# A change to a kernel

A Trainium2 kernel in Tile for eight cores. Each change is traced through the code before it is run; then its result is given, and at the end why.

## The inputs

From the reference program:

~~~python
D_MODEL = 1024
BATCH = 1
SEQ = 512
DEPTH = 1
N_HEADS = 8
N_KV = 2
GQ = N_HEADS // N_KV
HD = 64
Q_WIDTH = N_HEADS * HD
KV_WIDTH = N_KV * HD
WINDOW = 128
BLK = 128
N_FGROUPS = 4
FG_DIM = 128
F_WIDTH = N_FGROUPS * FG_DIM
N_BUCKETS = 32
MAX_DIST = 128
D_FF = 2816
EPS = 1e-6
NEG = -1e30
IN_WIDTH = Q_WIDTH + 2 * KV_WIDTH + F_WIDTH + 2 * D_MODEL
kernel_name = "hybrid_window_gqa_fnet_gated_macaron"
_drawn_inputs = setup_float32
def setup_float32(seed: int = 0) -> dict:
    key = jax.random.key(0)
    ks = jax.random.split(key, 20)
    f32 = jnp.float32
    def w(k, shape, fan_in):
        return jax.random.normal(k, shape, f32) * (fan_in ** -0.5)
    def gain(k, shape):
        return 1.0 + 0.02 * jax.random.normal(k, shape, f32)
    return {
        "x": jax.random.normal(ks[0], (BATCH, SEQ, D_MODEL), f32),
        "g_ffn1": gain(ks[1], (DEPTH, D_MODEL)),
        "w_up1": w(ks[2], (DEPTH, D_MODEL, 2 * D_FF), D_MODEL),
        "w_down1": w(ks[3], (DEPTH, D_FF, D_MODEL), D_FF),
        "g_mix": gain(ks[4], (DEPTH, D_MODEL)),
        "w_in": w(ks[5], (DEPTH, D_MODEL, IN_WIDTH), D_MODEL),
        "b_gate": 0.01 * jax.random.normal(ks[6], (DEPTH, 2 * D_MODEL), f32),
        "sink": 0.5 * jax.random.normal(ks[7], (DEPTH, N_HEADS), f32),
        "rel_bias": 0.5 * jax.random.normal(ks[8], (N_BUCKETS, N_HEADS), f32),
        "w_branch_a": w(ks[9], (DEPTH, Q_WIDTH, D_MODEL), Q_WIDTH),
        "w_branch_b": w(ks[10], (DEPTH, F_WIDTH, D_MODEL), F_WIDTH),
        "w_out": w(ks[11], (DEPTH, D_MODEL, D_MODEL), D_MODEL),
        "g_ffn2": gain(ks[12], (DEPTH, D_MODEL)),
        "w_up2": w(ks[13], (DEPTH, D_MODEL, 2 * D_FF), D_MODEL),
        "w_down2": w(ks[14], (DEPTH, D_FF, D_MODEL), D_FF),
        "g_final": gain(ks[15], (D_MODEL,)),
    }
def setup_float32(seed=0):
    import zlib
    import numpy as np
    out = dict(_drawn_inputs(seed))
    spreads = {}
    factors = {'g_ffn1': 6.11,
     'g_mix': 7.208,
     'b_gate': 64.0,
     'sink': 8.0,
     'g_ffn2': 7.717,
     'g_final': 8.168}
    for name, (base, spread) in spreads.items():
        noise = np.random.default_rng([zlib.crc32(name.encode()), seed]).standard_normal(out[name].shape)
        drawn = base * np.exp(spread * noise) if base else spread * noise
        out[name] = __import__('jax').numpy.asarray(drawn.astype(out[name].dtype))
    for name, factor in factors.items():
        out[name] = (out[name] * factor).astype(out[name].dtype)
    return out
def setup_inputs():
    return {k: jnp.asarray(v).astype(jnp.bfloat16) for k, v in setup_float32(0).items()}
~~~

## The kernel

This version passes the check below.

~~~python
import numpy as np
import ml_dtypes
import concourse.bass as bass
import concourse.tile as tile
from concourse import mybir
BF = mybir.dt.bfloat16
F32 = mybir.dt.float32
F16 = mybir.dt.float16
I32 = mybir.dt.int32
MAGIC = float(0x5F3759DF - (1 << 22))
ACT = mybir.ActivationFunctionType
ALU = mybir.AluOpType
AX = mybir.AxisListType
ENG = mybir.EngineType
ALL = ("core_a", "core_b", "hbm")
EPS = 1e-6
HID = 352
UPW = 2 * HID
def input_shard_spec():
    return {
        "w_down1": (None, ALL, None),
        "w_down2": (None, ALL, None),
        "w_branch_a": (None, None, ALL),
        "w_branch_b": (None, None, ALL),
        "w_out": (None, ALL, None),
    }
def _constants():
    p = np.arange(128)
    ident = np.eye(128)
    ones = np.full((128, 128), 1.0 / 1024)
    sel = (p[:, None] % 16 == np.arange(16)[None, :]).astype(np.float64)
    ang = 2 * np.pi * np.outer(p, p) / 128
    cst = np.concatenate([ident, ones, 0.25 * sel, 0.5 * sel, np.cos(ang), np.sin(ang)], axis=1)
    s = np.arange(512)
    k1 = np.arange(257)
    k2 = np.arange(1, 256)
    a1 = 2 * np.pi * (np.outer(s, k1) % 512) / 512
    a2 = 2 * np.pi * (np.outer(s, k2) % 512) / 512
    dft = np.concatenate([np.cos(a1), np.sin(a2)], axis=1) / 256.0
    dft = dft.reshape(4, 128, 512).transpose(1, 0, 2).reshape(128, 2048)
    rel = np.arange(512) - 255
    n = np.abs(rel)
    half, max_exact = 16, 8
    n_safe = np.maximum(n, 1).astype(np.float32)
    large = max_exact + (np.log(n_safe / max_exact) / np.log(128 / max_exact) * (half - max_exact)).astype(np.int32)
    large = np.minimum(large, half - 1)
    bucket = (rel > 0).astype(np.int32) * half + np.where(n < max_exact, n, large)
    onehot = np.zeros((33, 512))
    for i in range(512):
        if n[i] <= 128:
            onehot[bucket[i], i] = 1.0
        else:
            onehot[32, i] = -1e30
    bf = lambda a: np.ascontiguousarray(a.astype(np.float32)).astype(ml_dtypes.bfloat16)
    return bf(cst), bf(dft), bf(onehot)
def kernel(tc, ins, outs):
    nc = tc.nc
    out = outs[0]
    cst_np, dft_np, oh_np = _constants()
    cst_d = nc.inline_tensor(cst_np, name="cst_tab")
    dft_d = nc.inline_tensor(dft_np, name="dft_tab")
    oh_d = nc.inline_tensor(oh_np, name="oh_tab")
    sync, act, dve, pe, pool = nc.sync, nc.scalar, nc.vector, nc.tensor, nc.gpsimd
    pid = sync.partition_id()
    from contextlib import ExitStack
    with ExitStack() as es:
        sb = es.enter_context(tc.sbuf_pool(name="sb", bufs=1))
        wk = es.enter_context(tc.sbuf_pool(name="wk", bufs=2))
        dr = es.enter_context(tc.tile_pool(name="dr", bufs=1, space=bass.MemoryType.DRAM))
        psA = es.enter_context(tc.psum_pool(name="psA", bufs=4))
        psD = es.enter_context(tc.psum_pool(name="psD", bufs=2))
        psS = es.enter_context(tc.psum_pool(name="psS", bufs=2))
        def mm_tile():
            return psA.tile([128, 512], F32, name="mm")
        def dn_tile():
            return psD.tile([128, 512], F32, name="dn")
        def sm_tile():
            return psS.tile([128, 512], F32, name="sm")
        xloc = sb.tile([64, 1024], BF, name="xloc")
        cst = sb.tile([128, 288], BF, name="cst")
        trg = sb.tile([128, 256], BF, name="trg")
        ident, ones = cst[:, 0:128], cst[:, 128:256]
        sel25, sel50 = cst[:, 256:272], cst[:, 272:288]
        cosd, sind = trg[:, 0:128], trg[:, 128:256]
        gb = sb.tile([34, 128], BF, name="gb")
        wu = [sb.tile([128, 8 * UPW + 32], BF, name=f"wu{l}") for l in range(2)]
        wd = [sb.tile([128, 3, 1024], BF, name=f"wd{l}") for l in range(2)]
        wqk = sb.tile([128, 8, 128], BF, name="wqk")
        wvf = sb.tile([128, 8, 128], BF, name="wvf")
        wg = sb.tile([128, 2, 8, 128], BF, name="wg")
        wba = sb.tile([64, 8, 128], BF, name="wba")
        wbb = sb.tile([128, 4, 128], BF, name="wbb")
        wo = sb.tile([128, 1024], BF, name="wo")
        dft = sb.tile([128, 4, 512], BF, name="dft")
        oh = sb.tile([33, 512], BF, name="oh")
        rb = sb.tile([33, 1], BF, name="rb")
        skb = sb.tile([1, 1], BF, name="skb")
        scr = dr.tile([128, 512], F32, name="scr")
        bias = sb.tile([128, 384], F32, name="bias")
        w_in = ins["w_in"][0]
        def load_up(l, w, parts):
            v = wu[l][:, 0 : 8 * UPW].rearrange("p (c k f) -> p c k f", c=8, k=2)
            src = w[0].rearrange("(c p) (k f) -> p c k f", p=128, k=2)
            n = 8 // parts
            for i in range(parts):
                for k in range(2):
                    sync.dma_start(out=v[:, i * n : i * n + n, k], in_=src[:, i * n : i * n + n, k, bass.ds(pid * HID, HID)])
        def load_down(l, w):
            sync.dma_start(out=wd[l][:, 0:2, :], in_=w[0, 0:256].rearrange("(c p) f -> p c f", p=128))
            sync.dma_start(out=wd[l][0:96, 2, :], in_=w[0, 256:352])
        def load_in(dst, start, n):
            sync.dma_start(out=dst, in_=w_in[:, bass.ds(start, n)].rearrange("(c p) f -> p c f", p=128))
        def gate(t):
            dve.memset(t, 0.0)
        act.dma_start(out=cst[:], in_=cst_d[:, 0:288])
        for i, g in enumerate(("g_ffn1", "g_mix", "g_ffn2", "g_final")):
            src = ins[g][0] if len(ins[g].shape) == 2 else ins[g][:]
            act.dma_start(out=gb[8 * i : 8 * i + 8, :], in_=src.rearrange("(c p) -> c p", p=128))
        xr = ins["x"][0].rearrange("(j r) d -> j r d", j=4)
        sync.dma_start(out=xloc[:], in_=xr[:, bass.ds(pid * 16, 16), :])
        load_up(0, ins["w_up1"], 1)
        bg = ins["b_gate"][0].rearrange("(k r p) -> k r p", k=2, p=128)
        sync.dma_start(out=gb[32:34, :], in_=bg[:, bass.ds(pid, 1), :].rearrange("k r p -> (k r) p"))
        sync.dma_start(out=rb[0:32, :], in_=ins["rel_bias"][:, bass.ds(pid, 1)])
        sync.dma_start(out=skb[:], in_=ins["sink"][:, bass.ds(pid, 1)])
        sync.dma_start(out=oh[:], in_=oh_d[:, :])
        def LOADS1():
            gate(wd[0][0:1, 0, 0:1])
            load_down(0, ins["w_down1"])
            load_in(wqk[:, :, 0:64], pid * 64, 64)
            load_in(wqk[:, :, 64:128], (pid // 4) * 64 + 512, 64)
            load_in(wvf[:, :, 0:64], (pid // 4) * 64 + 640, 64)
            load_in(wvf[:, :, 64:128], pid * 64 + 768, 64)
        def LOADS2():
            gate(wg[0:1, 0, 0, 0:1])
            load_in(wg[:, 0], pid * 128 + 1280, 128)
            load_in(wg[:, 1], pid * 128 + 2304, 128)
        def LOADS3():
            gate(dft[0:1, 0, 0:1])
            sync.dma_start(out=dft[:].rearrange("p c k -> p (c k)"), in_=dft_d[:, :])
            sync.dma_start(out=trg[:], in_=cst_d[:, 288:544])
            sync.dma_start(out=wbb[:], in_=ins["w_branch_b"][0].rearrange("(c p) f -> p c f", p=128))
        def LOADS4():
            gate(wba[0:1, 0, 0:1])
            sync.dma_start(out=wba[:], in_=ins["w_branch_a"][0].rearrange("(c p) f -> p c f", p=64))
            sync.dma_start(out=wo[:], in_=ins["w_out"][0])
        def LOADS5():
            gate(wu[1][0:1, 0:1])
            load_up(1, ins["w_up2"], 1)
        def LOADS6():
            gate(wd[1][0:1, 0, 0:1])
            load_down(1, ins["w_down2"])
        hsrc = [[sb.tile([128, 128], F16, name=f"hs{s}{j}") for j in range(4)] for s in range(3)]
        hall = [[sb.tile([128, 8, 8, 16], F16, name=f"ha{s}{j}") for j in range(4)] for s in range(3)]
        rc = [[sb.tile([128, 1024], BF, name=f"rc{s}{j}") for j in range(4)] for s in range(3)]
        rt = sb.tile([128, 512], BF, name="rt")
        rtall = sb.tile([128, 8, 512], BF, name="rtall")
        ot = [sb.tile([64, 128], BF, name=f"ot{n}") for n in range(4)]
        otall = [sb.tile([64, 8, 128], BF, name=f"oa{n}") for n in range(4)]
        yall = [sb.tile([128, 1024], BF, name=f"yall{j}") for j in range(4)]
        shared = [t[:] for s in range(3) for t in hall[s] + rc[s]] + [rtall[:]] + [t[:] for t in otall] + [t[:] for t in yall]
        cc = es.enter_context(tc.collective(replica_groups=[list(range(8))], shared_outs=shared, sems=36))
        semi = iter(cc.sems)
        def gather(dst, src, pat, dst_ap=None):
            s = next(semi)
            dst_ap = dst[:] if dst_ap is None else dst_ap
            n = cc.remote_dma_broadcast_einops(dst_ap, src, remote_sem=s, repeat=pat)
            cc.wait_inc(s, n, acquire=[dst_ap])
        def gatherh(dst, src):
            gather(dst, src[:], "R p f -> S p R f", dst_ap=dst[:].rearrange("p r c q -> p r (c q)"))
        def scatter(dst, src):
            s = next(semi)
            n = cc.remote_dma_broadcast_einops(dst[:], src[:], remote_sem=s, rearrange="R (S q) f -> S (R q) f")
            cc.wait_inc(s, n, acquire=[dst[:]])
        es.enter_context(tc.manual_schedule(engines={ENG.PE, ENG.Activation, ENG.DVE, ENG.Pool, ENG.SP}))
        gT = sb.tile([128, 34], F32, name="gT")
        xT = sb.tile([128, 8, 64], F32, name="xT")
        dve.memset(wu[0][:, 8 * UPW :], 0.0)
        dve.memset(wu[1][:, 8 * UPW :], 0.0)
        dve.memset(rb[32:33, :], 1.0)
        warm = sb.tile([128, 512], BF, name="warm")
        dve.memset(warm[:], 0.0)
        def rsqrt(src, n, nm):
            m2 = wk.tile([128, n], F32, name=nm + "m")
            y = wk.tile([128, n], F32, name=nm + "y")
            t = wk.tile([128, n], F32, name=nm + "t")
            dve.tensor_scalar(m2[:], src, EPS, 0.5, op0=ALU.add, op1=ALU.mult)
            dve.tensor_scalar(y[:].bitcast(I32), m2[:].bitcast(I32), -0.5, MAGIC, op0=ALU.mult, op1=ALU.add)
            for _ in range(2):
                dve.tensor_tensor(t[:], y[:], y[:], op=ALU.mult)
                dve.tensor_tensor(t[:], t[:], m2[:], op=ALU.mult)
                dve.scalar_tensor_tensor(y[:], t[:], 1.5, y[:], op0=ALU.subtract, op1=ALU.mult)
            return y
        def warmup(n):
            t = dn_tile()
            for _ in range(n):
                pe.matmul(t[:], lhsT=warm[:, 0:128], rhs=warm[:], start=True, stop=True)
        warmup(8)
        t = sm_tile()
        pe.matmul(t[:, 0:32], lhsT=gb[0:32, :], rhs=ident[0:32, 0:32], start=True, stop=True)
        act.activation(gT[:, 0:32], t[:, 0:32], ACT.Copy)
        xp = mm_tile()
        for c in range(8):
            pe.matmul(xp[:, c * 64 : c * 64 + 64], lhsT=xloc[:, c * 128 : c * 128 + 128], rhs=ident[0:64, 0:64], start=True, stop=True)
        xpv = xp[:].rearrange("p (c t) -> p c t", c=8)
        sq0 = sb.tile([128, 8, 64], BF, name="sq0")
        act.activation(sq0[:], xpv, ACT.Square)
        dve.tensor_copy(xT[:], xpv)
        ssp = sm_tile()
        for c in range(8):
            pe.matmul(ssp[:, 0:64], lhsT=ones, rhs=sq0[:, c, :], start=(c == 0), stop=(c == 7))
        gx0 = sb.tile([128, 8, 64], F32, name="gx0")
        dve.tensor_tensor(gx0[:], xT[:], gT[:, 0:8].unsqueeze(2).to_broadcast([128, 8, 64]), op=ALU.mult)
        rs0 = rsqrt(ssp[:, 0:64], 64, "r0")
        warmup(6)
        for j in range(4):
            sl = slice(16 * j, 16 * j + 16)
            dve.tensor_tensor(
                hsrc[0][j][:].rearrange("p (c q) -> p c q", c=8),
                gx0[:, :, sl],
                rs0[:, sl].unsqueeze(1).to_broadcast([128, 8, 16]),
                op=ALU.mult,
            )
            gatherh(hall[0][j], hsrc[0][j])
        LOADS1()
        xres = [[xT[:, :, 16 * j : 16 * j + 16] for j in range(4)]]
        for s in range(3):
            xres.append([sb.tile([128, 8, 16], F32, name=f"xr{s}{j}")[:] for j in range(4)])
        hid = {}
        gu = {}
        def upmm(l, j, base):
            ha = hall[0 if l == 0 else 2][j]
            t = mm_tile()
            for h in range(3):
                for c in range(8):
                    o = c * UPW + base + h * 128
                    pe.matmul(t[:, h * 128 : h * 128 + 128], lhsT=wu[l][:, o : o + 128], rhs=ha[:, :, c, :], start=(c == 0), stop=(c == 7))
            return t
        def UPA(l, j):
            g = upmm(l, j, 0)
            th = wk.tile([128, 384], F32, name="th")
            act.activation(th[:], g[:, 0:384], ACT.Tanh, scale=0.5)
            a = wk.tile([128, 384], F32, name="ag")
            dve.scalar_tensor_tensor(a[:], th[:], 1.0, g[:, 0:384], op0=ALU.add, op1=ALU.mult)
            gu[l, j] = a
        def UPB(l, j):
            a = gu[l, j]
            u = upmm(l, j, HID)
            hd = wk.tile([128, 3, 128], BF, name="hd")
            dve.tensor_tensor(hd[:].rearrange("p h t -> p (h t)"), a[:], u[:, 0:384], op=ALU.mult)
            hid[l, j] = hd
        def evac_rs(s, j, tiles):
            pd = wk.tile([128, 1024], BF, name="pd")
            dve.tensor_copy(pd[:, 0:512], tiles[0][:])
            act.activation(pd[:, 512:1024], tiles[1][:], ACT.Copy)
            scatter(rc[s][j], pd)
        def DOWN(l, j):
            hd = hid[l, j]
            tiles = []
            for half in range(2):
                t = dn_tile()
                for h in range(3):
                    k = 96 if h == 2 else 128
                    pe.matmul(t[:], lhsT=hd[0:k, h, :], rhs=wd[l][0:k, h, half * 512 : half * 512 + 512], start=(h == 0), stop=(h == 2))
                tiles.append(t)
            evac_rs(0 if l == 0 else 2, j, tiles)
        st = {}
        def SUM(s, j):
            sel = sel50 if s == 1 else sel25
            t = sm_tile()
            for c in range(8):
                pe.matmul(t[:, c * 16 : c * 16 + 16], lhsT=rc[s][j][:, c * 128 : c * 128 + 128], rhs=sel, start=True, stop=True)
            x1 = xres[s + 1][j]
            dve.tensor_tensor(x1, t[:, 0:128].rearrange("p (c q) -> p c q", c=8), xres[s][j], op=ALU.add)
            sq = wk.tile([128, 128], BF, name="sq")
            act.activation(sq[:].rearrange("p (c q) -> p c q", c=8), x1, ACT.Square)
            gx = wk.tile([128, 8, 16], F32, name="gx")
            gcol = gT[:, 8 * (s + 1) : 8 * (s + 1) + 8]
            dve.tensor_tensor(gx[:], x1, gcol.unsqueeze(2).to_broadcast([128, 8, 16]), op=ALU.mult)
            st[s, j] = (sq, gx)
        def NORM(s, j):
            sq, gx = st[s, j]
            t = sm_tile()
            pe.matmul(t[:, 0:128], lhsT=ones, rhs=sq[:], start=True, stop=True)
            ms = wk.tile([128, 16], F32, name="ms")
            dve.tensor_reduce(ms[:], t[:, 0:128].rearrange("p (c q) -> p q c", c=8), axis=AX.X, op=ALU.add)
            rs = rsqrt(ms[:], 16, "rn")
            rsb = rs[:].unsqueeze(1).to_broadcast([128, 8, 16])
            if s < 2:
                dve.tensor_tensor(hsrc[s + 1][j][:].rearrange("p (c q) -> p c q", c=8), gx[:], rsb, op=ALU.mult)
                gatherh(hall[s + 1][j], hsrc[s + 1][j])
            else:
                yT = wk.tile([128, 8, 16], BF, name="yT")
                dve.tensor_tensor(yT[:], gx[:], rsb, op=ALU.mult)
                yq = wk.tile([16, 1024], BF, name="yq")
                for half in range(2):
                    t = dn_tile()
                    for c in range(4):
                        pe.matmul(t[0:16, c * 128 : c * 128 + 128], lhsT=yT[:, half * 4 + c, :], rhs=ident, start=True, stop=True)
                    if half == 0:
                        dve.tensor_copy(yq[:, 0:512], t[0:16, :])
                    else:
                        act.activation(yq[:, 512:1024], t[0:16, :], ACT.Copy)
                gather(yall[j], yq[:], "R q f -> S (R q) f")
                sync.dma_start(out=out[0, 128 * j : 128 * j + 128, :], in_=yall[j][:])
        qT = sb.tile([64, 512], F16, name="qT")
        kT = sb.tile([64, 512], F16, name="kT")
        vf = sb.tile([128, 4, 128], BF, name="vf")
        at = {}
        ga = sb.tile([128, 2, 512], F32, name="ga")
        skt = sb.tile([128, 1], F32, name="skt")
        def ZQ(j):
            ha = hall[1][j]
            t = mm_tile()
            for c in range(8):
                pe.matmul(t[:, 0:128], lhsT=wqk[:, c, :], rhs=ha[:, :, c, :], start=(c == 0), stop=(c == 7))
            sl = slice(128 * j, 128 * j + 128)
            act.activation(qT[:, sl], t[0:64, 0:128], ACT.Copy, scale=0.125)
            dve.tensor_copy(kT[:, sl], t[64:128, 0:128])
            t = mm_tile()
            for c in range(8):
                pe.matmul(t[:, 0:128], lhsT=wvf[:, c, :], rhs=ha[:, :, c, :], start=(c == 0), stop=(c == 7))
            vt = wk.tile([128, 128], BF, name="vft")
            act.activation(vt[:], t[:, 0:128], ACT.Copy)
            at["vt", j] = vt
        def ZV(j):
            t = mm_tile()
            pe.matmul(t[:, 0:128], lhsT=at["vt", j][:], rhs=ident, start=True, stop=True)
            dve.tensor_copy(vf[:, j, :], t[:, 0:128])
        def ZG(j, ks=(0, 1)):
            ha = hall[1][j]
            for k in ks:
                t = mm_tile()
                for c in range(8):
                    pe.matmul(t[:, k * 128 : k * 128 + 128], lhsT=wg[:, k, c, :], rhs=ha[:, :, c, :], start=(c == 0), stop=(c == 7))
                act.activation(ga[:, k, 128 * j : 128 * j + 128], t[:, k * 128 : k * 128 + 128], ACT.Tanh, bias=gT[:, 32 + k : 33 + k], scale=0.5)
        def SCORE(n):
            lo, hi = max(n - 1, 0), min(n + 2, 4)
            w = (hi - lo) * 128
            b0 = (lo - (n - 1)) * 128
            t = mm_tile()
            pe.matmul(t[:, 0:w], lhsT=qT[:, n * 128 : n * 128 + 128], rhs=kT[:, lo * 128 : hi * 128], start=True, stop=True)
            sc = wk.tile([128, 384], F32, name="sc")
            mx = wk.tile([128, 1], F32, name="mx")
            dve.tensor_tensor_reduce(sc[:, 0:w], t[:, 0:w], bias[:, b0 : b0 + w], scale=1.0, scalar=skt[:], op0=ALU.add, op1=ALU.max, accum_out=mx[:])
            nm = wk.tile([128, 1], F32, name="nm")
            dve.tensor_scalar(nm[:], mx[:], -1.0, None, op0=ALU.mult)
            pp = wk.tile([128, 384], BF, name="pp")
            sm = wk.tile([128, 1], F32, name="sme")
            act.activation(pp[:, 0:w], sc[:, 0:w], ACT.Exp, bias=nm[:], accum_out=sm[:])
            es_ = wk.tile([128, 1], F32, name="esk")
            act.activation(es_[:], nm[:], ACT.Exp, bias=skt[:])
            den = wk.tile([128, 1], F32, name="den")
            dve.tensor_tensor(den[:], sm[:], es_[:], op=ALU.add)
            rd = wk.tile([128, 1], F32, name="rd")
            dve.reciprocal(rd[:], den[:])
            dg = wk.tile([128, 128], BF, name="dg")
            dve.tensor_scalar(dg[:], ident, rd[:], None, op0=ALU.mult)
            at[n] = (pp, dg, lo, hi)
        def PV(n):
            pp, dg, lo, hi = at[n]
            w = (hi - lo) * 128
            t = mm_tile()
            for i in range(hi - lo):
                pe.matmul(t[:, i * 128 : i * 128 + 128], lhsT=pp[:, i * 128 : i * 128 + 128], rhs=dg[:], start=True, stop=True)
            pt = wk.tile([128, 384], BF, name="pt")
            act.activation(pt[:, 0:w], t[:, 0:w], ACT.Copy)
            t = mm_tile()
            for i in range(hi - lo):
                pe.matmul(t[0:64, 0:128], lhsT=vf[:, lo + i, 0:64], rhs=pt[:, i * 128 : i * 128 + 128], start=(i == 0), stop=(i == hi - lo - 1))
            sl = slice(n * 128, n * 128 + 128)
            dve.tensor_copy(ot[n][:], t[0:64, 0:128])
            gather(otall[n], ot[n][:], "R d t -> S d R t")
        def TABLES():
            t = sm_tile()
            pe.matmul(t[:, 0:2], lhsT=gb[32:34, :], rhs=ident[32:34, 32:34], start=True, stop=True)
            act.activation(gT[:, 32:34], t[:, 0:2], ACT.Copy, scale=0.5)
            rbb = sb.tile([33, 128], BF, name="rbb")
            dve.tensor_copy(rbb[:], rb[:, 0:1].to_broadcast([33, 128]))
            t = mm_tile()
            pe.matmul(t[:], lhsT=rbb[:], rhs=oh[:], start=True, stop=True)
            bt = sb.tile([128, 512], F32, name="bt")
            act.activation(bt[:], t[:], ACT.Copy)
            sync.dma_start(out=scr[:], in_=bt[:])
            flat = scr[:].rearrange("a b -> (a b)")
            toep = bass.AP(flat.tensor, flat.offset + 127, [[511, 128], [1, 384]])
            sync.dma_start(out=bias[:], in_=toep)
            one1 = sb.tile([1, 128], BF, name="one1")
            dve.memset(one1[:], 1.0)
            t = sm_tile()
            pe.matmul(t[:, 0:1], lhsT=one1[:], rhs=skb[:], start=True, stop=True)
            dve.tensor_copy(skt[:], t[:, 0:1])
        wcs = sb.tile([128, 2, 8, 128], BF, name="wcs")
        def WFOLD():
            for k, m in ((0, cosd), (1, sind)):
                for h in range(2):
                    t = mm_tile()
                    for r in range(4):
                        pe.matmul(
                            t[64:128, r * 128 : r * 128 + 128],
                            lhsT=m[:, (r % 2) * 64 : (r % 2) * 64 + 64],
                            rhs=wbb[:, 2 * h + r // 2, :],
                            start=True,
                            stop=True,
                        )
                    dst = wcs[64:128, k, 4 * h : 4 * h + 4].rearrange("p g f -> p (g f)")
                    if k == 0:
                        act.activation(dst, t[64:128, :], ACT.Copy)
                    else:
                        dve.tensor_copy(dst, t[64:128, :])
        def RDFT():
            t = mm_tile()
            for j in range(4):
                pe.matmul(t[64:128, :], lhsT=vf[:, j, 64:128], rhs=dft[:, j, :], start=(j == 0), stop=(j == 3))
            act.activation(rt[64:128, 0:256], t[64:128, 0:256], ACT.Copy)
            dve.tensor_copy(rt[64:128, 256:512], t[64:128, 256:512])
            gather(rtall, rt[64:128, :], "R d t -> S d R t", dst_ap=rtall[64:128])
        yb = sb.tile([128, 512], F32, name="yb")
        def YB():
            t1, t2 = mm_tile(), mm_tile()
            for r in range(8):
                pe.matmul(t1[:, 0:257], lhsT=wcs[64:128, 0, r, :], rhs=rtall[64:128, r, 0:257], start=(r == 0), stop=(r == 7))
            for r in range(8):
                pe.matmul(t2[:, 0:255], lhsT=wcs[64:128, 1, r, :], rhs=rtall[64:128, r, 257:512], start=(r == 0), stop=(r == 7))
            pc = sb.tile([128, 257], F32, name="pc")
            act.activation(pc[:], t1[:, 0:257], ACT.Copy)
            dve.tensor_copy(yb[:, 0:1], pc[:, 0:1])
            dve.tensor_copy(yb[:, 256:257], pc[:, 256:257])
            dve.tensor_tensor(yb[:, 1:256], pc[:, 1:256], t2[:, 0:255], op=ALU.subtract)
            dve.tensor_tensor(yb[:, 511:256:-1], pc[:, 1:256], t2[:, 0:255], op=ALU.add)
        def BR(j):
            sl = slice(128 * j, 128 * j + 128)
            t = mm_tile()
            for r in range(8):
                pe.matmul(t[:, 0:128], lhsT=wba[:, r, :], rhs=otall[j][:, r, :], start=(r == 0), stop=(r == 7))
            m1 = wk.tile([128, 128], F32, name="m1")
            m2 = wk.tile([128, 128], F32, name="m2")
            mx = wk.tile([128, 128], BF, name="mxt")
            dve.scalar_tensor_tensor(m2[:], ga[:, 1, sl], 1.0, yb[:, sl], op0=ALU.add, op1=ALU.mult)
            dve.scalar_tensor_tensor(m1[:], ga[:, 0, sl], 1.0, t[:, 0:128], op0=ALU.add, op1=ALU.mult)
            dve.tensor_tensor(mx[:], m1[:], m2[:], op=ALU.add)
            at["m", j] = mx
        def WO(j):
            tiles = []
            for half in range(2):
                t = dn_tile()
                pe.matmul(t[:], lhsT=at["m", j][:], rhs=wo[:, half * 512 : half * 512 + 512], start=True, stop=True)
                tiles.append(t)
            evac_rs(1, j, tiles)
        UPA(0, 0)
        TABLES()
        UPB(0, 0)
        UPA(0, 1)
        LOADS2()
        UPB(0, 1)
        DOWN(0, 0)
        UPA(0, 2)
        SUM(0, 0)
        UPB(0, 2)
        NORM(0, 0)
        LOADS3()
        DOWN(0, 1)
        UPA(0, 3)
        SUM(0, 1)
        UPB(0, 3)
        NORM(0, 1)
        DOWN(0, 2)
        DOWN(0, 3)
        ZQ(0)
        SUM(0, 2)
        ZQ(1)
        NORM(0, 2)
        ZV(0)
        SCORE(0)
        SUM(0, 3)
        ZV(1)
        ZG(0, (0,))
        NORM(0, 3)
        LOADS4()
        ZG(0, (1,))
        PV(0)
        ZQ(2)
        ZV(2)
        SCORE(1)
        ZQ(3)
        ZV(3)
        SCORE(2)
        RDFT()
        SCORE(3)
        LOADS5()
        PV(1)
        ZG(1)
        PV(2)
        WFOLD()
        PV(3)
        YB()
        LOADS6()
        BR(0)
        ZG(2)
        WO(0)
        BR(1)
        WO(1)
        ZG(3)
        BR(2)
        WO(2)
        SUM(1, 0)
        BR(3)
        NORM(1, 0)
        WO(3)
        SUM(1, 1)
        NORM(1, 1)
        UPA(1, 0)
        SUM(1, 2)
        UPB(1, 0)
        NORM(1, 2)
        SUM(1, 3)
        UPA(1, 1)
        NORM(1, 3)
        UPB(1, 1)
        DOWN(1, 0)
        UPA(1, 2)
        SUM(2, 0)
        UPB(1, 2)
        NORM(2, 0)
        DOWN(1, 1)
        UPA(1, 3)
        SUM(2, 1)
        UPB(1, 3)
        NORM(2, 1)
        DOWN(1, 2)
        DOWN(1, 3)
        SUM(2, 2)
        NORM(2, 2)
        SUM(2, 3)
        NORM(2, 3)
~~~

## The check

Each version is built for the chip and then run in the instruction-level simulator with its race detector on. The run must end, and the outputs must be finite and agree with the reference within bounds. A version can fail by a data race, a semaphore race, a deadlock, NaN or inf, wrong values, a read of memory that it has not written, or a refusal by the build. The simulator fills memory that was never written with NaN and refuses most reads of bytes that still belong to an earlier tile. Tile gives a tile its slot at its first write; tiles of one tag take their slots in the order in which the code first writes them, while other ready work may be reordered; a deadlock over slots is found when the kernel is built.

## Change 1, to the kernel above

~~~diff
--- before.py
+++ after.py
@@ -7,7 +7,8 @@
 F32 = mybir.dt.float32
 F16 = mybir.dt.float16
 I32 = mybir.dt.int32
-MAGIC = float(0x5F3759DF - (1 << 22))
+MAGIC = float(0x5F204000)
+RS_R1, RS_B, RS_C0, RS_C3 = 2.0172807434242364, -1.3375883791519332, 1.765450589203098, -0.6877953664671215
 ACT = mybir.ActivationFunctionType
 ALU = mybir.AluOpType
 AX = mybir.AxisListType
@@ -30,7 +31,11 @@
     ones = np.full((128, 128), 1.0 / 1024)
     sel = (p[:, None] % 16 == np.arange(16)[None, :]).astype(np.float64)
     ang = 2 * np.pi * np.outer(p, p) / 128
-    cst = np.concatenate([ident, ones, 0.25 * sel, 0.5 * sel, np.cos(ang), np.sin(ang)], axis=1)
+    one = np.ones((128, 64))
+    epsr = np.zeros((128, 128))
+    epsr[0] = np.float32(EPS).astype(ml_dtypes.bfloat16).astype(np.float64)
+    epsr[1] = EPS - epsr[0]
+    cst = np.concatenate([ident, ones, 0.5 * sel, epsr, one, np.cos(ang), np.sin(ang)], axis=1)
     s = np.arange(512)
     k1 = np.arange(257)
     k2 = np.arange(1, 256)
@@ -77,12 +82,14 @@
         def sm_tile():
             return psS.tile([128, 512], F32, name="sm")
         xloc = sb.tile([64, 1024], BF, name="xloc")
-        cst = sb.tile([128, 288], BF, name="cst")
+        cst = sb.tile([128, 464], BF, name="cst")
         trg = sb.tile([128, 256], BF, name="trg")
         ident, ones = cst[:, 0:128], cst[:, 128:256]
-        sel25, sel50 = cst[:, 256:272], cst[:, 272:288]
+        sel50, epsr, one = cst[:, 256:272], cst[0:2, 272:400], cst[0:2, 400:464]
         cosd, sind = trg[:, 0:128], trg[:, 128:256]
-        gb = sb.tile([34, 128], BF, name="gb")
+        g1b = sb.tile([8, 128], BF, name="g1b")
+        gb = sb.tile([24, 128], BF, name="gb")
+        gbg = sb.tile([2, 128], BF, name="gbg")
         wu = [sb.tile([128, 8 * UPW + 32], BF, name=f"wu{l}") for l in range(2)]
         wd = [sb.tile([128, 3, 1024], BF, name=f"wd{l}") for l in range(2)]
         wqk = sb.tile([128, 8, 128], BF, name="wqk")
@@ -95,8 +102,8 @@
         oh = sb.tile([33, 512], BF, name="oh")
         rb = sb.tile([33, 1], BF, name="rb")
         skb = sb.tile([1, 1], BF, name="skb")
-        scr = dr.tile([128, 512], F32, name="scr")
-        bias = sb.tile([128, 384], F32, name="bias")
+        scr = dr.tile([1, 512], BF, name="scr")
+        bias = sb.tile([128, 384], BF, name="bias")
         w_in = ins["w_in"][0]
         def load_up(l, w, parts):
             v = wu[l][:, 0 : 8 * UPW].rearrange("p (c k f) -> p c k f", c=8, k=2)
@@ -112,15 +119,16 @@
             sync.dma_start(out=dst, in_=w_in[:, bass.ds(start, n)].rearrange("(c p) f -> p c f", p=128))
         def gate(t):
             dve.memset(t, 0.0)
-        act.dma_start(out=cst[:], in_=cst_d[:, 0:288])
-        for i, g in enumerate(("g_ffn1", "g_mix", "g_ffn2", "g_final")):
-            src = ins[g][0] if len(ins[g].shape) == 2 else ins[g][:]
-            act.dma_start(out=gb[8 * i : 8 * i + 8, :], in_=src.rearrange("(c p) -> c p", p=128))
+        act.dma_start(out=cst[:], in_=cst_d[:, 0:464])
+        act.dma_start(out=g1b[:], in_=ins["g_ffn1"][0].rearrange("(c p) -> c p", p=128))
         xr = ins["x"][0].rearrange("(j r) d -> j r d", j=4)
         sync.dma_start(out=xloc[:], in_=xr[:, bass.ds(pid * 16, 16), :])
         load_up(0, ins["w_up1"], 1)
+        for i, g in enumerate(("g_mix", "g_ffn2", "g_final")):
+            src = ins[g][0] if len(ins[g].shape) == 2 else ins[g][:]
+            sync.dma_start(out=gb[8 * i : 8 * i + 8, :], in_=src.rearrange("(c p) -> c p", p=128))
         bg = ins["b_gate"][0].rearrange("(k r p) -> k r p", k=2, p=128)
-        sync.dma_start(out=gb[32:34, :], in_=bg[:, bass.ds(pid, 1), :].rearrange("k r p -> (k r) p"))
+        sync.dma_start(out=gbg[:], in_=bg[:, bass.ds(pid, 1), :].rearrange("k r p -> (k r) p"))
         sync.dma_start(out=rb[0:32, :], in_=ins["rel_bias"][:, bass.ds(pid, 1)])
         sync.dma_start(out=skb[:], in_=ins["sink"][:, bass.ds(pid, 1)])
         sync.dma_start(out=oh[:], in_=oh_d[:, :])
@@ -131,25 +139,35 @@
             load_in(wqk[:, :, 64:128], (pid // 4) * 64 + 512, 64)
             load_in(wvf[:, :, 0:64], (pid // 4) * 64 + 640, 64)
             load_in(wvf[:, :, 64:128], pid * 64 + 768, 64)
-        def LOADS2():
-            gate(wg[0:1, 0, 0, 0:1])
-            load_in(wg[:, 0], pid * 128 + 1280, 128)
-            load_in(wg[:, 1], pid * 128 + 2304, 128)
-        def LOADS3():
-            gate(dft[0:1, 0, 0:1])
-            sync.dma_start(out=dft[:].rearrange("p c k -> p (c k)"), in_=dft_d[:, :])
-            sync.dma_start(out=trg[:], in_=cst_d[:, 288:544])
+        def GPIECE(k, h):
+            gate(wg[0:1, k, 4 * h, 0:1])
+            start = pid * 128 + (1280 + 1024 * k)
+            src = w_in[:, bass.ds(start, 128)].rearrange("(c p) f -> p c f", p=128)
+            sync.dma_start(out=wg[:, k, 4 * h : 4 * h + 4], in_=src[:, 4 * h : 4 * h + 4])
+        def BPIECE():
+            gate(trg[0:1, 0:1])
+            sync.dma_start(out=trg[:], in_=cst_d[:, 464:720])
             sync.dma_start(out=wbb[:], in_=ins["w_branch_b"][0].rearrange("(c p) f -> p c f", p=128))
-        def LOADS4():
+        def DPIECE(h):
+            gate(dft[0:1, 2 * h, 0:1])
+            sync.dma_start(out=dft[:, 2 * h : 2 * h + 2].rearrange("p c k -> p (c k)"), in_=dft_d[:, 1024 * h : 1024 * h + 1024])
+        def APIECE():
             gate(wba[0:1, 0, 0:1])
             sync.dma_start(out=wba[:], in_=ins["w_branch_a"][0].rearrange("(c p) f -> p c f", p=64))
+        def OPIECE():
+            gate(wo[0:1, 0:1])
             sync.dma_start(out=wo[:], in_=ins["w_out"][0])
-        def LOADS5():
-            gate(wu[1][0:1, 0:1])
-            load_up(1, ins["w_up2"], 1)
-        def LOADS6():
-            gate(wd[1][0:1, 0, 0:1])
-            load_down(1, ins["w_down2"])
+        def UPIECE(k, i):
+            v = wu[1][:, 0 : 8 * UPW].rearrange("p (c k f) -> p c k f", c=8, k=2)
+            src = ins["w_up2"][0].rearrange("(c p) (k f) -> p c k f", p=128, k=2)
+            sl = slice(4 * i, 4 * i + 4)
+            gate(v[0:1, 4 * i, k, 0:1])
+            sync.dma_start(out=v[:, sl, k], in_=src[:, sl, k, bass.ds(pid * HID, HID)])
+        def WPIECE(h):
+            w = ins["w_down2"]
+            gate(wd[1][0:1, h, 0:1])
+            n = 96 if h == 2 else 128
+            sync.dma_start(out=wd[1][0:n, h, :], in_=w[0, h * 128 : h * 128 + n])
         hsrc = [[sb.tile([128, 128], F16, name=f"hs{s}{j}") for j in range(4)] for s in range(3)]
         hall = [[sb.tile([128, 8, 8, 16], F16, name=f"ha{s}{j}") for j in range(4)] for s in range(3)]
         rc = [[sb.tile([128, 1024], BF, name=f"rc{s}{j}") for j in range(4)] for s in range(3)]
@@ -180,16 +198,16 @@
         dve.memset(rb[32:33, :], 1.0)
         warm = sb.tile([128, 512], BF, name="warm")
         dve.memset(warm[:], 0.0)
-        def rsqrt(src, n, nm):
-            m2 = wk.tile([128, n], F32, name=nm + "m")
+        def rsqrt(m, n, nm):
             y = wk.tile([128, n], F32, name=nm + "y")
             t = wk.tile([128, n], F32, name=nm + "t")
-            dve.tensor_scalar(m2[:], src, EPS, 0.5, op0=ALU.add, op1=ALU.mult)
-            dve.tensor_scalar(y[:].bitcast(I32), m2[:].bitcast(I32), -0.5, MAGIC, op0=ALU.mult, op1=ALU.add)
-            for _ in range(2):
-                dve.tensor_tensor(t[:], y[:], y[:], op=ALU.mult)
-                dve.tensor_tensor(t[:], t[:], m2[:], op=ALU.mult)
-                dve.scalar_tensor_tensor(y[:], t[:], 1.5, y[:], op0=ALU.subtract, op1=ALU.mult)
+            q = wk.tile([128, n], F32, name=nm + "q")
+            dve.tensor_scalar(y[:].bitcast(I32), m.bitcast(I32), -0.5, MAGIC, op0=ALU.mult, op1=ALU.add)
+            dve.tensor_tensor(t[:], y[:], y[:], op=ALU.mult)
+            dve.tensor_tensor(t[:], t[:], m, op=ALU.mult)
+            dve.scalar_tensor_tensor(q[:], t[:], RS_B, t[:], op0=ALU.add, op1=ALU.mult)
+            dve.scalar_tensor_tensor(y[:], t[:], RS_R1, y[:], op0=ALU.subtract, op1=ALU.mult)
+            dve.scalar_tensor_tensor(y[:], q[:], RS_C0, y[:], op0=ALU.add, op1=ALU.mult)
             return y
         def warmup(n):
             t = dn_tile()
@@ -197,8 +215,8 @@
                 pe.matmul(t[:], lhsT=warm[:, 0:128], rhs=warm[:], start=True, stop=True)
         warmup(8)
         t = sm_tile()
-        pe.matmul(t[:, 0:32], lhsT=gb[0:32, :], rhs=ident[0:32, 0:32], start=True, stop=True)
-        act.activation(gT[:, 0:32], t[:, 0:32], ACT.Copy)
+        pe.matmul(t[:, 0:8], lhsT=g1b[:], rhs=ident[0:8, 0:8], start=True, stop=True)
+        act.activation(gT[:, 0:8], t[:, 0:8], ACT.Copy, scale=RS_C3)
         xp = mm_tile()
         for c in range(8):
             pe.matmul(xp[:, c * 64 : c * 64 + 64], lhsT=xloc[:, c * 128 : c * 128 + 128], rhs=ident[0:64, 0:64], start=True, stop=True)
@@ -207,8 +225,9 @@
         act.activation(sq0[:], xpv, ACT.Square)
         dve.tensor_copy(xT[:], xpv)
         ssp = sm_tile()
+        pe.matmul(ssp[:, 0:64], lhsT=epsr, rhs=one, start=True, stop=False)
         for c in range(8):
-            pe.matmul(ssp[:, 0:64], lhsT=ones, rhs=sq0[:, c, :], start=(c == 0), stop=(c == 7))
+            pe.matmul(ssp[:, 0:64], lhsT=ones, rhs=sq0[:, c, :], start=False, stop=(c == 7))
         gx0 = sb.tile([128, 8, 64], F32, name="gx0")
         dve.tensor_tensor(gx0[:], xT[:], gT[:, 0:8].unsqueeze(2).to_broadcast([128, 8, 64]), op=ALU.mult)
         rs0 = rsqrt(ssp[:, 0:64], 64, "r0")
@@ -238,10 +257,8 @@
             return t
         def UPA(l, j):
             g = upmm(l, j, 0)
-            th = wk.tile([128, 384], F32, name="th")
-            act.activation(th[:], g[:, 0:384], ACT.Tanh, scale=0.5)
             a = wk.tile([128, 384], F32, name="ag")
-            dve.scalar_tensor_tensor(a[:], th[:], 1.0, g[:, 0:384], op0=ALU.add, op1=ALU.mult)
+            act.activation(a[:], g[:, 0:384], ACT.Silu)
             gu[l, j] = a
         def UPB(l, j):
             a = gu[l, j]
@@ -266,10 +283,9 @@
             evac_rs(0 if l == 0 else 2, j, tiles)
         st = {}
         def SUM(s, j):
-            sel = sel50 if s == 1 else sel25
             t = sm_tile()
             for c in range(8):
-                pe.matmul(t[:, c * 16 : c * 16 + 16], lhsT=rc[s][j][:, c * 128 : c * 128 + 128], rhs=sel, start=True, stop=True)
+                pe.matmul(t[:, c * 16 : c * 16 + 16], lhsT=rc[s][j][:, c * 128 : c * 128 + 128], rhs=sel50, start=True, stop=True)
             x1 = xres[s + 1][j]
             dve.tensor_tensor(x1, t[:, 0:128].rearrange("p (c q) -> p c q", c=8), xres[s][j], op=ALU.add)
             sq = wk.tile([128, 128], BF, name="sq")
@@ -281,10 +297,10 @@
         def NORM(s, j):
             sq, gx = st[s, j]
             t = sm_tile()
-            pe.matmul(t[:, 0:128], lhsT=ones, rhs=sq[:], start=True, stop=True)
-            ms = wk.tile([128, 16], F32, name="ms")
-            dve.tensor_reduce(ms[:], t[:, 0:128].rearrange("p (c q) -> p q c", c=8), axis=AX.X, op=ALU.add)
-            rs = rsqrt(ms[:], 16, "rn")
+            pe.matmul(t[:, 0:16], lhsT=epsr, rhs=one[:, 0:16], start=True, stop=False)
+            for c in range(8):
+                pe.matmul(t[:, 0:16], lhsT=ones, rhs=sq[:, c * 16 : c * 16 + 16], start=False, stop=(c == 7))
+            rs = rsqrt(t[:, 0:16], 16, "rn")
             rsb = rs[:].unsqueeze(1).to_broadcast([128, 8, 16])
             if s < 2:
                 dve.tensor_tensor(hsrc[s + 1][j][:].rearrange("p (c q) -> p c q", c=8), gx[:], rsb, op=ALU.mult)
@@ -373,17 +389,18 @@
             gather(otall[n], ot[n][:], "R d t -> S d R t")
         def TABLES():
             t = sm_tile()
-            pe.matmul(t[:, 0:2], lhsT=gb[32:34, :], rhs=ident[32:34, 32:34], start=True, stop=True)
+            pe.matmul(t[:, 0:2], lhsT=gbg[:], rhs=ident[0:2, 0:2], start=True, stop=True)
             act.activation(gT[:, 32:34], t[:, 0:2], ACT.Copy, scale=0.5)
-            rbb = sb.tile([33, 128], BF, name="rbb")
-            dve.tensor_copy(rbb[:], rb[:, 0:1].to_broadcast([33, 128]))
-            t = mm_tile()
-            pe.matmul(t[:], lhsT=rbb[:], rhs=oh[:], start=True, stop=True)
-            bt = sb.tile([128, 512], F32, name="bt")
-            act.activation(bt[:], t[:], ACT.Copy)
+            t = sm_tile()
+            pe.matmul(t[:, 0:24], lhsT=gb[0:24, :], rhs=ident[0:24, 0:24], start=True, stop=True)
+            act.activation(gT[:, 8:32], t[:, 0:24], ACT.Copy, scale=RS_C3)
+            t = mm_tile()
+            pe.matmul(t[0:1, :], lhsT=rb[:], rhs=oh[:], start=True, stop=True)
+            bt = sb.tile([1, 512], BF, name="bt")
+            act.activation(bt[:], t[0:1, :], ACT.Copy)
             sync.dma_start(out=scr[:], in_=bt[:])
             flat = scr[:].rearrange("a b -> (a b)")
-            toep = bass.AP(flat.tensor, flat.offset + 127, [[511, 128], [1, 384]])
+            toep = bass.AP(flat.tensor, flat.offset + 127, [[-1, 128], [1, 384]])
             sync.dma_start(out=bias[:], in_=toep)
             one1 = sb.tile([1, 128], BF, name="one1")
             dve.memset(one1[:], 1.0)
@@ -448,72 +465,83 @@
                 tiles.append(t)
             evac_rs(1, j, tiles)
         UPA(0, 0)
+        UPB(0, 0)
         TABLES()
-        UPB(0, 0)
         UPA(0, 1)
-        LOADS2()
         UPB(0, 1)
         DOWN(0, 0)
+        GPIECE(0, 0)
         UPA(0, 2)
+        GPIECE(0, 1)
         SUM(0, 0)
         UPB(0, 2)
         NORM(0, 0)
-        LOADS3()
         DOWN(0, 1)
+        GPIECE(1, 0)
         UPA(0, 3)
+        GPIECE(1, 1)
         SUM(0, 1)
         UPB(0, 3)
         NORM(0, 1)
         DOWN(0, 2)
+        BPIECE()
         DOWN(0, 3)
         ZQ(0)
         SUM(0, 2)
-        ZQ(1)
+        ZG(0, (0,))
         NORM(0, 2)
         ZV(0)
+        ZG(0, (1,))
+        SUM(0, 3)
+        DPIECE(0)
+        ZQ(1)
+        NORM(0, 3)
         SCORE(0)
-        SUM(0, 3)
         ZV(1)
-        ZG(0, (0,))
-        NORM(0, 3)
-        LOADS4()
-        ZG(0, (1,))
+        WFOLD()
+        DPIECE(1)
         PV(0)
+        APIECE()
         ZQ(2)
         ZV(2)
         SCORE(1)
+        OPIECE()
         ZQ(3)
+        PV(1)
         ZV(3)
         SCORE(2)
         RDFT()
         SCORE(3)
-        LOADS5()
-        PV(1)
+        PV(2)
+        UPIECE(0, 0)
+        PV(3)
+        UPIECE(0, 1)
+        YB()
+        BR(0)
+        UPIECE(1, 0)
         ZG(1)
-        PV(2)
-        WFOLD()
-        PV(3)
-        YB()
-        LOADS6()
-        BR(0)
+        WO(0)
+        UPIECE(1, 1)
+        BR(1)
         ZG(2)
-        WO(0)
-        BR(1)
         WO(1)
+        BR(2)
+        SUM(1, 0)
         ZG(3)
-        BR(2)
+        NORM(1, 0)
         WO(2)
-        SUM(1, 0)
         BR(3)
-        NORM(1, 0)
+        SUM(1, 1)
         WO(3)
-        SUM(1, 1)
         NORM(1, 1)
+        WPIECE(0)
         UPA(1, 0)
         SUM(1, 2)
+        WPIECE(1)
         UPB(1, 0)
         NORM(1, 2)
         SUM(1, 3)
+        WPIECE(2)
         UPA(1, 1)
         NORM(1, 3)
         UPB(1, 1)
~~~

### Trace

1. Hunks in order.
- Constants: `MAGIC` becomes 0x5F204000; four `RS_*` numbers are added.
- `_constants`: `cst` columns become ident, ones, 0.5·sel, `epsr` and `one`, then cos and sin.
- Tiles: `cst` is 464 wide; `gb` splits into `g1b`, `gb[24]` and `gbg`; `scr` is [1,512] BF and `bias` is BF.
- Loads: three gains move to the sync queue; LOADS2 to LOADS6 become nine kinds of gated pieces.
- `rsqrt` takes its operand directly, with tags `y`, `t` and `q`. The `ssp` group and NORM gain an epsilon matmul.
- UPA uses `ACT.Silu`; SUM always uses `sel50`.
- TABLES: one-row bias and a step of -1 in `toep`.
- The call order is changed.

2. Column widths. 128+128+16+128+64 = 464, then 256 more gives 720. The slices `cst[:, 256:272]`, `cst[0:2, 272:400]` and `cst[0:2, 400:464]` match this, and `trg` takes `cst_d[:, 464:720]`, whose first 128 columns are cos. The DMA `cst_d[:, 0:464]` fills all of `cst` before any matmul reads it.

3. Does the epsilon matmul give EPS? `lhsT=epsr` is [2,128] and `rhs=one` is [2,64], so K=2, with both operands at partition 0. Each output is row 0 plus row 1, that is, bf16(EPS) plus its residue. Both `epsr` and `one` are BF. The first matmul has `start=True` on columns 0:64 and eight follow with `start=False`; nothing else opens a group in that bank meanwhile. The PSUM page of the Trainium skill says a write without the first flag adds where the bit is set, and the first matmul set these columns. In NORM the eight slices `sq[:, c*16 : c*16+16]`, for c=0 to 7, cover columns 0 to 127, and their sum replaces the removed `tensor_reduce`. The layout is `(c q)`, so output column q sums over c. The result agrees.

4. Is the new `rsqrt` right, sign included? It returns y0·(t−R1)·(t²+B·t+C0), with t = m·y0², and the factor C3 left out.
- m=1: y bits are 0x5F204000 − 0x1FC00000 = 0x3F604000, or 0.87598. t = 0.76733; t−R1 = −1.24995; q = −0.43758; q+C0 = 1.32787. The product with y0 is −1.45393, and times C3 it is 1.0000.
- m=1.5: y0 = 0.75098, t = 0.84595; the factors are −1.17133 and 1.34955. Times C3 and y0 this gives 0.8165, and the true value is 0.81650.
- m=3: y0 = 0.50098, t = 0.75293; the result is 0.57735, which is right.
- C3 has to reach all four gains. `gT[:, 0:8]` is copied with `scale=RS_C3`, and TABLES copies `gT[:, 8:32]` with the same scale. SUM uses columns 8(s+1), so s=0,1,2 reads g_mix, g_ffn2, g_final, the order in which `gb` is filled. Columns 32:34 keep 0.5 for the gate.

5. Are its operands legal? `m.bitcast(I32)` now reads PSUM on DVE. Reads of any dtype from PSUM are allowed to VectorE. `dve.tensor_tensor(t[:], t[:], m, ...)` has exactly one PSUM input; the page warns that two would read zeros, and no line has two. All outputs are in SBUF. `q` is written before `y` is overwritten, and the last line reads q and y only.

6. Silu scaling. Previously `a` was (tanh(g/2)+1)·g = 2·silu(g), and `sel25` made that 0.5·silu·u. Now `a` is silu(g) and `sel50` gives 0.5·silu·u. The case s=1 had `sel50` before as well. The ScalarE page names `Silu` among the functions. `a` is F32 in SBUF, fully written over 384 columns before UPB reads it.

7. The bias table. `lhsT=rb[:]` is [33,1] and `rhs=oh[:]` is [33,512], output `t[0:1, :]`: one row, one bank. Rows 0:32 of `rb` come by DMA and row 32 from `dve.memset(rb[32:33, :], 1.0)`, as printed. Every `oh` column has one nonzero entry, so a value is a bf16 bias or bf16(−1e30), and the BF copy loses nothing.
The old address was 127+511p+j, that is, row p, column 127−p+j. The new one is 127−p+j in the single row. p=0, j=0 is 127; p=64, j=10 is 73; p=127, j=0 is 0; p=0, j=383 is 510. All lie in 0 to 511, which `bt` wrote.
Does the read stay ordered behind the write of `scr`? It uses `flat.tensor`, the same handle. Even an extent counted naively from 127 overlaps the write of 0:512, so the dependency is found. How the builder treats a negative DRAM step is not printed. The addresses themselves are sound, and the step falls on a DRAM source, not on an SBUF partition.

8. Gain loads. `g1b[:]` against `ident[0:8,0:8]`, `gb[0:24]` against `ident[0:24,0:24]` and `gbg[:]` against `ident[0:2,0:2]` all start at partition 0. TABLES runs after UPB(0,0) and before SUM(0,0), the first reader of columns 8:16.

9. Weight pieces. GPIECE is called for (0,0),(0,1),(1,0),(1,1); the starts are pid·128+1280 and +2304, the old offsets, and the first `ZG(0,(0,))` comes later. DPIECE(0) fills `dft` chunks 0–1 from columns 0:1024 and DPIECE(1) chunks 2–3 from 1024:2048; both precede RDFT. BPIECE precedes WFOLD, APIECE precedes BR(0), OPIECE precedes WO(0).
UPIECE runs over k=0,1 and i=0,1, so chunks 0–3 and 4–7 of both halves are there before UPA(1,0). WPIECE covers rows 0:128, 128:256 and 256:352, before DOWN(1,0). DOWN reads only 96 rows of chunk 2, which matches. The pad read at c=7 (h=2, base 352, up to column 736) is covered by the memset of `wu[1][:, 8*UPW:]`.
Each gate memset lies inside the region that its own DMA overwrites, so no zero survives.

10. Data order of the calls. SCORE(0) follows ZQ(0) and ZQ(1); PV(0) follows ZV(0) and ZV(1). SCORE(1) follows ZQ(2), and PV(1) follows ZV(2). SCORE(2) follows ZQ(3); RDFT follows ZV(3). YB follows RDFT and WFOLD. ZG(1), ZG(2), ZG(3) each precede the BR of the same index, and SUM(1,j) follows WO(j) for all four j. ZQ(2) follows NORM(0,2), and ZQ(3) follows NORM(0,3).

11. Can slots form a cycle? `pp` and `dg` have two slots: SCORE(2) takes the slot of 0, whose last reader PV(0) is already past; SCORE(3) takes that of 1, after PV(1). `hd`: UPB(0,2) comes after DOWN(0,0), and UPB(0,3) after DOWN(0,1). `vft` and `mxt` each have at most one live tile before their readers. `sq`/`gx`: each SUM is followed by its NORM before two more SUMs. The `sm` bank in NORM now lives through `rsqrt`, and the next one but one waits only on earlier work. Every wait points backwards.

12. Collective semaphores. 4 first gathers, 12 scatters, 8 middle gathers, 4 final, 4 from PV and 1 from RDFT make 33, under `sems=36`. Every call takes a fresh one, and the order is the same on every core. Destinations are separate per stage and j, so the reordering overwrites nothing still unread.

13. Space: `bias`, `bt`, `rbb` and `th` shrink or vanish by more than the small new tiles add.

14. Weighing. No fault was followed to an end. The riskiest new access is `toep` with `[[-1, 128], [1, 384]]`. It is closed by `sync.dma_start(out=scr[:], in_=bt[:])`, which writes all of 0:512 through the same tensor, while the read spans 0 to 510. Remaining doubt rests on builder treatment of that step. The forecast is a pass.

Verdict before the run: it passes the check (chance of passing: 88 in 100).

### Result

The version was refused by the build.

~~~text
ValueError: I-364: neuron-cc cannot compile the DMA traced at kernel.py:462. Its source access pattern on scr_133 is [[-1, 128], [1, 384]] ([step, count] in elements, after Bass reshaped it to match the other side), starting at element 127. Dim 0 has a step of -1, and only a later dim may step backwards through DRAM. Issue one DMA for each step of dim 0, or copy in forward order and reorder afterwards (a matmul with a flipped identity reverses the partitions of finite values).
~~~

## Trying a fix

Step 7 finds the changed access and step 14 leaves its negative step as the open doubt. The message's [[-1, 128], [1, 384]] from element 127 on scr_133 is `toep`; dim 0's step of -1 is refused, although the addresses 0 to 510 are sound.

~~~diff
--- before.py
+++ after.py
@@ -36,5 +36,5 @@
     epsr[0] = np.float32(EPS).astype(ml_dtypes.bfloat16).astype(np.float64)
     epsr[1] = EPS - epsr[0]
-    cst = np.concatenate([ident, ones, 0.5 * sel, epsr, one, np.cos(ang), np.sin(ang)], axis=1)
+    cst = np.concatenate([ident, ones, 0.5 * sel, epsr, one, np.cos(ang), np.sin(ang), ident[:, ::-1]], axis=1)
     s = np.arange(512)
     k1 = np.arange(257)
@@ -84,8 +84,8 @@
         xloc = sb.tile([64, 1024], BF, name="xloc")
         cst = sb.tile([128, 464], BF, name="cst")
-        trg = sb.tile([128, 256], BF, name="trg")
+        trg = sb.tile([128, 384], BF, name="trg")
         ident, ones = cst[:, 0:128], cst[:, 128:256]
         sel50, epsr, one = cst[:, 256:272], cst[0:2, 272:400], cst[0:2, 400:464]
-        cosd, sind = trg[:, 0:128], trg[:, 128:256]
+        cosd, sind, flip = trg[:, 0:128], trg[:, 128:256], trg[:, 256:384]
         g1b = sb.tile([8, 128], BF, name="g1b")
         gb = sb.tile([24, 128], BF, name="gb")
@@ -105,4 +105,5 @@
         scr = dr.tile([1, 512], BF, name="scr")
         bias = sb.tile([128, 384], BF, name="bias")
+        rev = sb.tile([128, 384], BF, name="rev")
         w_in = ins["w_in"][0]
         def load_up(l, w, parts):
@@ -147,5 +148,5 @@
         def BPIECE():
             gate(trg[0:1, 0:1])
-            sync.dma_start(out=trg[:], in_=cst_d[:, 464:720])
+            sync.dma_start(out=trg[:], in_=cst_d[:, 464:848])
             sync.dma_start(out=wbb[:], in_=ins["w_branch_b"][0].rearrange("(c p) f -> p c f", p=128))
         def DPIECE(h):
@@ -401,6 +402,6 @@
             sync.dma_start(out=scr[:], in_=bt[:])
             flat = scr[:].rearrange("a b -> (a b)")
-            toep = bass.AP(flat.tensor, flat.offset + 127, [[-1, 128], [1, 384]])
-            sync.dma_start(out=bias[:], in_=toep)
+            toep = bass.AP(flat.tensor, flat.offset, [[1, 128], [1, 384]])
+            sync.dma_start(out=rev[:], in_=toep)
             one1 = sb.tile([1, 128], BF, name="one1")
             dve.memset(one1[:], 1.0)
@@ -408,4 +409,8 @@
             pe.matmul(t[:, 0:1], lhsT=one1[:], rhs=skb[:], start=True, stop=True)
             dve.tensor_copy(skt[:], t[:, 0:1])
+        def BIAS():
+            t = mm_tile()
+            pe.matmul(t[:, 0:384], lhsT=flip, rhs=rev[:], start=True, stop=True)
+            dve.tensor_copy(bias[:], t[:, 0:384])
         wcs = sb.tile([128, 2, 8, 128], BF, name="wcs")
         def WFOLD():
@@ -497,4 +502,5 @@
         ZQ(1)
         NORM(0, 3)
+        BIAS()
         SCORE(0)
         ZV(1)
~~~

The read now steps forward in both dims over elements 0 to 510. The flipped identity sends row 127-p to row p, giving element 127-p+j exactly from finite bf16 values. `BPIECE` loads the flip before `BIAS`, which runs before the first `SCORE`. One `mm` tile and two small SBUF widenings are added, with backward waits only. The main risk is a second fault that the refusal hid, perhaps in the piecewise loads or the PSUM bitcast. Chance of passing: 83 in 100.

The patched version passed the check.

The run confirms that the patched version builds and passes; it was not run on a chip. The patch cures the fault for the check: the refused read is gone and the one-row `scr` stays. It gives up loading `bias` directly, adding a matmul and a copy before `SCORE(0)`. Of the forecast's "two small SBUF widenings" only `trg` is a widening; `rev = sb.tile([128, 384], BF, name="rev")` is a new tile.

## Why change 1 failed

The rule comes from the build's message alone: in a DMA's DRAM access pattern dim 0 must not step backwards, and only a later dim may. Before the change, `[[511, 128], [1, 384]]` over a 128-row `scr` stepped forward in dim 0, because each partition read its own copy of the row. Shrinking `scr` to one row removed those copies, but did not need a negative step.

On a chip. The build refuses this version, so no program exists and nothing reaches a chip.

The trace in hindsight. Step 7 visited the right place and left the builder's treatment open, but called the addresses sound and added that the step falls on a DRAM source, which does not make it legal. Step 14 then wrote that the access "is closed by" the write of `scr`; that write settles initialisation and range, not legality. It still named the doubt about the builder, yet forecast a pass at 88 in 100.

The change's diff showed a forward 511 replaced by -1 in dim 0. That change of sign was the point to weigh more heavily, though the exact rule appears only in the message. Step 7's claim that "the dependency is found" was inferred too, since the printed code does not show how Tile computes the extent of a negative step; the patched version no longer rests on it.

Step 1 miscounts: LOADS2 to LOADS6 become seven piece functions, not nine. The values recounted in step 4 and the 33 semaphores of step 12 hold.

To carry over. When a change turns a DMA's DRAM source pattern backwards, check the sign of dim 0's step apart from the range of addresses: by this message, only a later dim may step backwards through DRAM.
